# Attention block kernel: output-projection weight split, mask and shift rows of the head tiles, DMA queue for the softmax shift, early load of layer-norm gains, VectorE/GpSimd share of the probability split

A Trainium2 kernel in Tile, reviewed for correctness before it was run.

## The reference

~~~python
import jax, jax.numpy as jnp
from jax import lax
import numpy as np
D_MODEL = 1024
BATCH = 1
SEQ = 1024
DEPTH = 1
CHUNK = 64
N_META = 16
Q_BLOCK = 128
D_CONV = 512
CONV_WIDTH = 31
N_HEADS = 8
QK_NOPE = 64
QK_ROPE = 32
V_HEAD = 64
D_ATTN = N_HEADS * V_HEAD
Q_LORA = 384
KV_LORA = 256
ROPE_THETA = 10000.0
D_MIX = D_CONV + D_ATTN
D_IN = 2 * D_CONV + Q_LORA + KV_LORA + QK_ROPE
D_FF = 2816
FFN_CONV_WIDTH = 3
EPS = 1e-6
NEG = -1e30
kernel_name = 'hymba_conformer_mla_convffn_block'
def rms_norm(x, g):
    xf = x.astype(jnp.float32)
    y = xf * lax.rsqrt(jnp.mean(xf * xf, axis=-1, keepdims=True) + EPS)
    return (y * g.astype(jnp.float32)).astype(x.dtype)
def layer_norm(x, g, b):
    xf = x.astype(jnp.float32)
    mu = jnp.mean(xf, axis=-1, keepdims=True)
    var = jnp.mean(jnp.square(xf - mu), axis=-1, keepdims=True)
    y = (xf - mu) * lax.rsqrt(var + EPS)
    return (y * g.astype(jnp.float32) + b.astype(jnp.float32)).astype(x.dtype)
def causal_depthwise_conv(x, w, b):
    k = w.shape[0]
    y = lax.conv_general_dilated(
        x, w[:, None, :].astype(x.dtype), window_strides=(1,), padding=[(k - 1, 0)],
        dimension_numbers=('NWC', 'WIO', 'NWC'), feature_group_count=x.shape[-1])
    return y + b.astype(x.dtype)
def rope(x, cos, sin):
    half = x.shape[-1] // 2
    x1, x2 = x[..., :half], x[..., half:]
    return jnp.concatenate([x1 * cos - x2 * sin, x2 * cos + x1 * sin], axis=-1)
def block_causal_attention(q, k, v, chunk_id):
    b, l, h, dqk = q.shape
    dv = v.shape[-1]
    nblk = l // Q_BLOCK
    qb = q.reshape(b, nblk, Q_BLOCK, h, dqk).transpose(1, 0, 2, 3, 4)
    cb = chunk_id.reshape(nblk, Q_BLOCK)
    scale = dqk ** -0.5
    def one_block(args):
        qi, ci = args
        s = jnp.einsum('bqhd,bkhd->bhqk', qi, k, preferred_element_type=jnp.float32) * scale
        visible = ci[:, None] >= chunk_id[None, :]
        s = jnp.where(visible[None, None], s, NEG)
        p = jax.nn.softmax(s, axis=-1)
        return jnp.einsum('bhqk,bkhd->bqhd', p.astype(v.dtype), v)
    o = lax.map(one_block, (qb, cb))
    return o.transpose(1, 0, 2, 3, 4).reshape(b, l, h * dv)
def hybrid_layer(h, cos, sin, chunk_id, mix_norm_g, w_in, q_norm_g, w_uq, kv_norm_g, w_ukv,
                 conv_w, conv_b, conv_ln_g, conv_ln_b, conv_out_g, attn_out_g, w_out,
                 ffn_norm_g, w_ffn_up, ffn_conv_w, ffn_conv_b, w_ffn_down):
    b, l, _ = h.shape
    n = rms_norm(h, mix_norm_g)
    z = n @ w_in.astype(h.dtype)
    a, gate, c_q, c_kv, k_r = jnp.split(
        z, [D_CONV, 2 * D_CONV, 2 * D_CONV + Q_LORA, 2 * D_CONV + Q_LORA + KV_LORA], axis=-1)
    u = a * jax.nn.sigmoid(gate)
    u = causal_depthwise_conv(u, conv_w, conv_b)
    u = jax.nn.silu(layer_norm(u, conv_ln_g, conv_ln_b))
    q = (rms_norm(c_q, q_norm_g) @ w_uq.astype(h.dtype)).reshape(b, l, N_HEADS, QK_NOPE + QK_ROPE)
    kv = (rms_norm(c_kv, kv_norm_g) @ w_ukv.astype(h.dtype)).reshape(b, l, N_HEADS, QK_NOPE + V_HEAD)
    q_nope, q_rot = q[..., :QK_NOPE], q[..., QK_NOPE:]
    k_nope, v = kv[..., :QK_NOPE], kv[..., QK_NOPE:]
    q_rot = rope(q_rot, cos[:, None, :], sin[:, None, :])
    k_rot = rope(k_r, cos, sin)
    qf = jnp.concatenate([q_nope, q_rot], axis=-1)
    kf = jnp.concatenate(
        [k_nope, jnp.broadcast_to(k_rot[:, :, None, :], (b, l, N_HEADS, QK_ROPE))], axis=-1)
    o = block_causal_attention(qf, kf, v, chunk_id)
    mix = jnp.concatenate([rms_norm(u, conv_out_g), rms_norm(o, attn_out_g)], axis=-1)
    h = h + mix @ w_out.astype(h.dtype)
    n2 = rms_norm(h, ffn_norm_g)
    up = causal_depthwise_conv(n2 @ w_ffn_up.astype(h.dtype), ffn_conv_w, ffn_conv_b)
    g, val = up[..., :D_FF], up[..., D_FF:]
    return h + (jax.nn.silu(g) * val) @ w_ffn_down.astype(h.dtype)
def setup_inputs(seed: int = 0) -> dict:
    key = jax.random.key(seed)
    ks = jax.random.split(key, 24)
    f32 = jnp.float32
    def nrm(k, shape, scale):
        return jax.random.normal(k, shape, f32) * scale
    def gain(k, shape):
        return 1.0 + 0.02 * jax.random.normal(k, shape, f32)
    L = DEPTH
    return {
        'x': jax.random.normal(ks[0], (BATCH, SEQ, D_MODEL), f32),
        'meta_tokens': nrm(ks[1], (N_META, D_MODEL), 1.0),
        'mix_norm_g': gain(ks[2], (L, D_MODEL)),
        'w_in': nrm(ks[3], (L, D_MODEL, D_IN), D_MODEL ** -0.5),
        'q_norm_g': gain(ks[4], (L, Q_LORA)),
        'w_uq': nrm(ks[5], (L, Q_LORA, N_HEADS * (QK_NOPE + QK_ROPE)), Q_LORA ** -0.5),
        'kv_norm_g': gain(ks[6], (L, KV_LORA)),
        'w_ukv': nrm(ks[7], (L, KV_LORA, N_HEADS * (QK_NOPE + V_HEAD)), KV_LORA ** -0.5),
        'conv_w': nrm(ks[8], (L, CONV_WIDTH, D_CONV), CONV_WIDTH ** -0.5),
        'conv_b': nrm(ks[9], (L, D_CONV), 0.02),
        'conv_ln_g': gain(ks[10], (L, D_CONV)),
        'conv_ln_b': nrm(ks[11], (L, D_CONV), 0.02),
        'conv_out_g': gain(ks[12], (L, D_CONV)),
        'attn_out_g': gain(ks[13], (L, D_ATTN)),
        'w_out': nrm(ks[14], (L, D_MIX, D_MODEL), D_MIX ** -0.5),
        'ffn_norm_g': gain(ks[15], (L, D_MODEL)),
        'w_ffn_up': nrm(ks[16], (L, D_MODEL, 2 * D_FF), D_MODEL ** -0.5),
        'ffn_conv_w': nrm(ks[17], (L, FFN_CONV_WIDTH, 2 * D_FF), FFN_CONV_WIDTH ** -0.5),
        'ffn_conv_b': nrm(ks[18], (L, 2 * D_FF), 0.02),
        'w_ffn_down': nrm(ks[19], (L, D_FF, D_MODEL), D_FF ** -0.5),
        'final_norm_g': gain(ks[20], (D_MODEL,)),
    }
def reference(x, meta_tokens, mix_norm_g, w_in, q_norm_g, w_uq, kv_norm_g, w_ukv,
              conv_w, conv_b, conv_ln_g, conv_ln_b, conv_out_g, attn_out_g, w_out,
              ffn_norm_g, w_ffn_up, ffn_conv_w, ffn_conv_b, w_ffn_down, final_norm_g):
    b, s, d = x.shape
    l_real = N_META + s
    l_pad = ((l_real + Q_BLOCK - 1) // Q_BLOCK) * Q_BLOCK
    meta = jnp.broadcast_to(meta_tokens[None].astype(x.dtype), (b, N_META, d))
    pad = jnp.zeros((b, l_pad - l_real, d), x.dtype)
    h = jnp.concatenate([meta, x, pad], axis=1)
    pos = jnp.arange(l_pad, dtype=jnp.int32)
    chunk_id = jnp.where(pos < N_META, 0, 1 + (pos - N_META) // CHUNK).astype(jnp.int32)
    inv_freq = 1.0 / (ROPE_THETA ** (jnp.arange(0, QK_ROPE, 2, dtype=jnp.float32) / QK_ROPE))
    ang = pos.astype(jnp.float32)[:, None] * inv_freq[None, :]
    cos = jnp.cos(ang).astype(x.dtype)
    sin = jnp.sin(ang).astype(x.dtype)
    for i in range(DEPTH):
        h = hybrid_layer(h, cos, sin, chunk_id, mix_norm_g[i], w_in[i], q_norm_g[i], w_uq[i],
                         kv_norm_g[i], w_ukv[i], conv_w[i], conv_b[i], conv_ln_g[i], conv_ln_b[i],
                         conv_out_g[i], attn_out_g[i], w_out[i], ffn_norm_g[i], w_ffn_up[i],
                         ffn_conv_w[i], ffn_conv_b[i], w_ffn_down[i])
    h = rms_norm(h, final_norm_g)
    return h[:, N_META:N_META + s]
_first_inputs = setup_inputs
def setup_inputs(seed=0):
    import zlib
    import numpy as np
    out = dict(_first_inputs(seed))
    spreads = {}
    factors = {'q_norm_g': 5.335,
     'kv_norm_g': 3.26,
     'conv_b': 2.718,
     'conv_ln_g': 4.178,
     'conv_ln_b': 4.823,
     'conv_out_g': 5.347,
     'attn_out_g': 5.254,
     'ffn_norm_g': 5.017,
     'ffn_conv_b': 5.115,
     'final_norm_g': 2.947}
    for name, (base, spread) in spreads.items():
        noise = np.random.default_rng([zlib.crc32(name.encode()), seed]).standard_normal(out[name].shape)
        drawn = base * np.exp(spread * noise) if base else spread * noise
        out[name] = __import__('jax').numpy.asarray(drawn.astype(out[name].dtype))
    for name, factor in factors.items():
        out[name] = (out[name] * factor).astype(out[name].dtype)
    return out
_narrow_inputs = setup_inputs
def setup_inputs(seed=0):
    out = dict(_narrow_inputs(seed))
    wider = {'conv_ln_g': 3.04, 'conv_out_g': 3.29, 'attn_out_g': 3.32, 'final_norm_g': 3.31}
    for name, times in wider.items():
        mean = out[name].mean()
        out[name] = (mean + times * (out[name] - mean)).astype(out[name].dtype)
    return out
_drawn_inputs = setup_inputs
def setup_inputs(seed=0):
    import zlib
    import numpy as np
    out = dict(_drawn_inputs(seed))
    spreads = {}
    factors = {}
    for name, (base, spread) in spreads.items():
        noise = np.random.default_rng([zlib.crc32(name.encode()), seed]).standard_normal(out[name].shape)
        drawn = base * np.exp(spread * noise) if base else spread * noise
        out[name] = __import__('jax').numpy.asarray(drawn.astype(out[name].dtype))
    for name, factor in factors.items():
        out[name] = (out[name] * factor).astype(out[name].dtype)
    return out
~~~

## The kernel before

This version passed the check below.

Parts that the change does not touch are left out, as marked.

~~~python
from contextlib import ExitStack
import numpy as np
import concourse.bass as bass
import concourse.tile as tile
from concourse import mybir
from concourse.masks import make_identity
from concourse._compat import with_exitstack
F32 = mybir.dt.float32
F32R = mybir.dt.float32r
I32 = mybir.dt.int32
AF = mybir.ActivationFunctionType
ALU = mybir.AluOpType
AX = mybir.AxisListType
PSUM = bass.MemoryType.PSUM
DRAM = bass.MemoryType.DRAM
P = 128
D = 1024
SEQ = 1024
NMETA = 16
T = NMETA + SEQ
TP = T + 16
Q0 = 14
NQ = T - Q0
CHUNK = 64
DC = 512
NTAP = 31
H = 8
DN = 64
DR = 32
DV = 64
QL = 384
KL = 256
FF = 2816
NFF = FF // P
EPS = 1e-6
NEG = -(2.0 ** 100)
SCALE = float((DN + DR) ** -0.5)
ROPE_THETA = 10000.0
NPAGES = 43
KT = [(0, 80)] + [(80 + 128 * i, 128) for i in range(7)] + [(976, 80)]
KG = [(0, 3), (3, 6), (6, 9)]
QT = [(16 + 128 * j, 128) for j in range(8)]
BLK = [(14, 336), (336, 720), (720, 1040)]
UNITS = [
# ... lines 45 to 54 left out
SCH = [(0, 258), (258, 514)]
HALF = 514
# ... lines 57 to 70 left out
NMASK = 19
RM = DN + DR + NMASK
def rope_tables():
    inv_freq = (1.0 / (np.float32(ROPE_THETA) ** (np.arange(0, DR, 2, dtype=np.float32) / np.float32(DR)))).astype(np.float32)
    ang = np.arange(TP, dtype=np.float32)[:, None] * inv_freq[None, :]
    return np.cos(ang).astype(np.float32), np.sin(ang).astype(np.float32)
@with_exitstack
def block_kernel(ctx: ExitStack, tc: tile.TileContext, a: dict, out: bass.AP):
    nc = tc.nc
    V, S, G, PE, SY = nc.vector, nc.scalar, nc.gpsimd, nc.tensor, nc.sync
    cpool = ctx.enter_context(tc.tile_pool(name="consts", bufs=1))
    pages = ctx.enter_context(tc.tile_pool(name="pages", bufs=NPAGES))
    tiny = ctx.enter_context(tc.tile_pool(name="tiny", bufs=16))
    psum = ctx.enter_context(tc.tile_pool(name="psum", bufs=8, space=PSUM))
    dram = ctx.enter_context(tc.tile_pool(name="dram", bufs=1, space=DRAM))
    front = ExitStack()
    small = front.enter_context(tc.tile_pool(name="small", bufs=2))
    make = ExitStack()
    early = make.enter_context(tc.tile_pool(name="early", bufs=3))
# ... lines 90 to 95 left out
    def page(name, shape, dt=F32):
        return pages.tile(shape, dt, name=nm(name), tag="pg")
    def aux(name, shape, dt=F32):
        if not back:
            return page(name, shape, dt)
        return back[0].tile(shape, dt, name=nm(name), tag="aux")
    def halfpage(name, shape):
        return small.tile(shape, F32, name=nm(name), tag="half", bufs=1)
    def ea(name, tag, shape):
        return early.tile(shape, F32, name=nm(name), tag=tag)
    def pb(name, tag, shape, dt=F32):
        return prob[0].tile(shape, dt, name=nm(name), tag=tag, bufs=3 if tag == "p32" else 4)
    def ti(name, n=16):
        return tiny.tile([P, n], F32, name=nm(name), tag="ti")
    def bank(name):
        return psum.tile([P, 512], F32, name=nm(name), tag="b")
    def f(x):
        return x.bitcast(F32)
    ident = cpool.tile([P, P], F32, name="ident")
    make_identity(nc, ident)
    cosq = cpool.tile([P, 9, 16], F32, name="cosq")
    mixT = cpool.tile([P, 8], F32, name="mixT")
    sinq = cpool.tile([P, 9, 16], F32, name="sinq")
    krall = early.tile([P, 9, 2, 16], F32, name="krall", bufs=1)
    G.memset(krall, 0.0)
    latT = cpool.tile([P, 5], F32, name="latT")
    outT = cpool.tile([P, 8], F32, name="outT")
    convw = cpool.tile([P, 4, NTAP + 1], F32, name="convw")
    convc = cpool.tile([P, 4, 15], F32, name="convc")
    ffnw = cpool.tile([P, 2 * NFF, 4], F32, name="ffnw")
    def transpose(dst, src, n):
        PE.transpose(out=dst, in_=src, identity=ident[:n, :n])
    def mm3(ps, terms, first=True, last=True):
        n = len(terms)
        for i, (wh, wl, xh, xl) in enumerate(terms):
            PE.matmul(ps, lhsT=wh, rhs=xh, start=(first and i == 0), stop=False)
            PE.matmul(ps, lhsT=wh, rhs=xl, start=False, stop=False)
            PE.matmul(ps, lhsT=wl, rhs=xh, start=False, stop=(last and i == n - 1))
    def split_ps(hi, lo, ps):
        S.activation(hi, ps, AF.Copy)
        V.tensor_tensor(lo, ps, f(hi), ALU.subtract)
    epst = cpool.tile([P, 1], F32, name="epst")
    G.memset(epst, EPS)
    def rsqrt(r, ss, scale, w, n=P, eps=EPS, root=False, eng=V):
        v, t = ti("v", w)[:n], ti("t", w)[:n]
        if root:
            S.activation(t, ss, AF.Sqrt, scale=scale, bias=epst[:n])
            V.reciprocal(r, t)
        else:
            i = ti("i", w)[:n]
            V.tensor_scalar(v, ss, scale, eps, ALU.mult, ALU.add)
            V.tensor_scalar(i.bitcast(I32), v.bitcast(I32), 1, None, ALU.logical_shift_right)
            V.tensor_scalar(r.bitcast(I32), i.bitcast(I32), -1, 0x5F3759DF, ALU.mult, ALU.add)
        eng.tensor_scalar(v, ss, -0.5 * scale, -0.5 * eps, ALU.mult, ALU.add)
        for _ in range(1 if root else 3):
            if w == 1:
# ... lines 152 to 157 left out
            else:
                eng.tensor_scalar(t, t, 1.5, None, ALU.add)
                eng.tensor_tensor(r, t, r, ALU.mult)
    w_in_k = a["w_in"].rearrange("(k p) c -> p k c", p=P)
    queue, ready = [], {}
    def want(key, src, shape):
        queue.append((key, src, shape))
    for m in range(4):
        want(("g", m), a["w_ag"][4 + m], [P, 8, P])
        want(("a", m), a["w_ag"][m], [P, 8, P])
    for k0 in (0, 3, 6):
        kk = min(3, 8 - k0)
        want(("kv", k0), w_in_k[:, k0:k0 + kk, 2 * DC + QL:], [P, kk, KL + DR])
    for k0 in (0, 2, 4, 6):
        want(("cq", k0), w_in_k[:, k0:k0 + 2, 2 * DC:2 * DC + QL], [P, 2, QL])
        want("uqr", a["w_uqr"].rearrange("(k p) c -> p k c", p=P), [P, 3, 256])
    uqn = a["w_uqn"].rearrange("(k p) c -> p k c", p=P)
# ... lines 175 to 177 left out
    want("uv", a["w_uv"].rearrange("(k p) c -> p k c", p=P), [P, 2, 512])
    for k in range(8):
        want(("out", k), a["w_out"][k * P:(k + 1) * P], [P, D])
    for half in range(2):
        for k in range(NFF):
            want(("down", half, k), a["w_down"][k * P:(k + 1) * P], [P, D])
    at = {key: i for i, (key, _, _) in enumerate(queue)}
    loaded, issued, raws = [0], [0], {}
    def load(upto):
        while loaded[0] < min(upto, len(queue)):
            key, src, shape = queue[loaded[0]]
            loaded[0] += 1
            raws[key] = aux("raw", shape)
            SY.dma_start(out=raws[key], in_=src)
    def fetch(upto, eng=None):
        while issued[0] < min(upto, len(queue)):
            key, src, shape = queue[issued[0]]
            issued[0] += 1
            load(issued[0])
            raw = raws.pop(key)
            wh, wl = page("wh", shape, F32R), page("wl", shape, F32R)
            if key[0] == "out":
                V.tensor_scalar(raw, raw, outT[:, key[1]:key[1] + 1], None, ALU.mult)
            if eng is None:
                S.activation(wh, raw, AF.Copy)
            else:
                eng.tensor_copy(wh, raw)
            G.tensor_tensor(wl, raw, f(wh), ALU.subtract)
            ready[key] = (wh, wl)
    def weight(key, ahead=3):
        fetch(at[key] + 1 + ahead)
        return ready[key]
    def load_x(i):
        pos, n = KT[i]
        xt = page("xt", [P, D])
        if i == 0:
            SY.dma_start(out=xt[:NMETA], in_=a["meta_tokens"])
            SY.dma_start(out=xt[NMETA:80], in_=a["x"][0:64])
        elif i == 8:
            G.memset(xt[64:80], 0.0)
            SY.dma_start(out=xt[:64], in_=a["x"][960:1024])
        else:
            SY.dma_start(out=xt, in_=a["x"][pos - NMETA:pos - NMETA + n])
        return xt
    ACH = [(0, 336), (336, 720), (720, 1040)]
    accs = []
    def glu(m, c, u, ahead=3):
        gh, gl = weight(("g", m), ahead)
        ah, al = weight(("a", m), ahead)
        c0, c1 = ACH[c]
# ... lines 228 to 233 left out
        mm3(pa[:, :w], [(ah[:, k], al[:, k], nH[k][:, c0:c1], nL[k][:, c0:c1]) for k in range(8)])
        return V.tensor_tensor(u[:, 16 + c0:16 + c1], pa[:, :w], sg, ALU.mult).ins
    def glu_page():
        u = page("u", [P, TP])
        G.memset(u[:, :16], 0.0)
        return u
    def conv31(m, u):
        acc = page("acc", [P, NQ])
        accs.append(acc)
        n = NQ // 2
        even, odd = u[:, 0:TP:2], u[:, 1:TP:2]
        y0, y1 = acc[:, 0:NQ:2], acc[:, 1:NQ:2]
        d = halfpage("d", [P, TP // 2 - 1])
        V.tensor_scalar(y1, odd[:, 15:15 + n], convw[:, m, 30:31], convw[:, m, 31:32], ALU.mult, ALU.add)
        for k in range(15):
            V.scalar_tensor_tensor(y1, odd[:, k:k + n], convc[:, m, k:k + 1], y1, ALU.mult, ALU.add)
        V.tensor_tensor(d, even[:, 1:], odd[:, :TP // 2 - 1], ALU.subtract)
        V.tensor_tensor(even, even, odd, ALU.subtract)
        for k in range(16):
            V.scalar_tensor_tensor(y0, even[:, k:k + n], convw[:, m, 2 * k:2 * k + 1], y0 if k else y1, ALU.mult, ALU.add)
# ... lines 254 to 277 left out
    def norm_x(g):
# ... lines 279 to 281 left out
        for j, i in enumerate(range(*KG[g])):
            n = KT[i][1]
            V.tensor_scalar(xns[j][:n], x_tiles[i][:n], r[:n, j:j + 1], None, ALU.mult)
        return xns
    def norm_each(g):
        xns = []
        for i in range(*KG[g]):
# ... lines 289 to 291 left out
            rsqrt(r[:n], ss[:n], 1.0 / D, 1, n, root=True)
            V.tensor_scalar(xn[:n], x_tiles[i][:n], r[:n], None, ALU.mult)
            xns.append(xn)
        return xns
    def transpose_x(g, xns, side=()):
# ... lines 297 to 300 left out
        for k in range(8):
            if g0 == 0:
                nH.append(page("nH", [P, TP], F32R))
                nL.append(page("nL", [P, TP], F32R))
            ps = bank("tp")
            for i in range(g0, g1):
                pos, n = KT[i]
                transpose(ps[:, pos - base:pos - base + n], xns[i - g0][:n, k * P:(k + 1) * P], n)
            hi, lo, gk = nH[k][:, base:end], nL[k][:, base:end], mixT[:, k:k + 1]
            S.activation(hi, ps[:, :end - base], AF.Copy, scale=gk)
            V.scalar_tensor_tensor(lo, ps[:, :end - base], gk, f(hi), ALU.mult, ALU.subtract)
            if k % 2 == 1:
                next(side, None)
    with tc.manual_schedule(engines={mybir.EngineType.DVE, mybir.EngineType.Activation}):
        xns = norm_each(0)
        fetch(1)
        fetch(2, V)
        transpose_x(0, xns)
        for _ in stats_x(1):
# ... lines 320 to 327 left out
        xns = norm_x(2)
        fetch(4)
        glu(0, 1, us[0], 0)
        transpose_x(2, xns)
# ... lines 332 to 355 left out
    def rope(dst, ps, i, n, g):
# ... lines 357 to 362 left out
        V.tensor_tensor(tb[:n, :, 1, :], ps[:, :, 0, :], sb, ALU.mult)
        G.tensor_tensor(dst[:, :, 0, :], ta[:n, :, 0, :], tb[:n, :, 0, :], ALU.subtract)
        G.tensor_tensor(dst[:, :, 1, :], ta[:n, :, 1, :], tb[:n, :, 1, :], ALU.add)
    class Latent:
# ... lines 367 to 371 left out
        def multiply(self, g, odd):
            g0, g1 = KG[g]
            if g == 0:
                self.wh, self.wl = [], []
                for k0 in range(0, 8, self.step):
                    wh, wl = weight((self.name, k0))
                    for j in range(min(self.step, 8 - k0)):
                        self.wh.append(wh[:, j])
                        self.wl.append(wl[:, j])
            ss = ti("ss", 4)
            G.memset(ss, 1.0)
# ... lines 383 to 385 left out
            for i in range(g0, g1):
                pos, n = KT[i]
                ps = bank("pc")
                mm3(ps[:n, :self.tot], [(nH[k][:, pos:pos + n], nL[k][:, pos:pos + n], self.wh[k], self.wl[k]) for k in range(8)])
                cn = ea("cn", "odd" if odd else "even", [P, self.width])
                S.activation(cn[:n], ps[:n, :self.width], AF.Square, accum_out=ss[:n, i - g0:i - g0 + 1])
                if self.extra:
                    S.activation(kr[:n, i - g0], ps[:n, self.width:self.tot].rearrange("p (x c) -> p x c", x=2), AF.Copy)
                cns.append(cn)
                pss.append(ps)
            self.work[g] = ss, cns, pss
            if self.extra:
# ... lines 398 to 402 left out
                G.tensor_tensor(tb[:, :, 1, :], kr[:, :, 0, :], sb, ALU.mult)
                G.tensor_tensor(kr[:, :, 0, :], ta[:, :, 0, :], tb[:, :, 0, :], ALU.subtract)
                G.tensor_tensor(kr[:, :, 1, :], ta[:, :, 1, :], tb[:, :, 1, :], ALU.add)
        def normalize(self, g):
# ... lines 407 to 414 left out
            for i in range(g0, g1):
                pos, n = KT[i]
                S.activation(cns[i - g0][:n], pss[i - g0][:n, :w], AF.Copy, scale=r[:n, i - g0:i - g0 + 1])
            nk = w // P
            for k in range(nk + (1 if self.extra else 0)):
                rows = P if k < nk else DR
                if g == 0:
                    self.cH.append(page(self.name + "H", [rows, TP], F32R))
                    self.cL.append(page(self.name + "L", [rows, TP], F32R))
                pt = bank("tp")
                for i in range(g0, g1):
# ... lines 426 to 429 left out
                if k < nk:
                    gk = latT[:, goff + k:goff + k + 1]
                    S.activation(hi, ps, AF.Copy, scale=gk)
                    V.scalar_tensor_tensor(lo, ps, gk, f(hi), ALU.mult, ALU.subtract)
                else:
                    split_ps(hi, lo, ps)
    lkv, lcq = Latent("kv", KL, 3, DR), Latent("cq", QL, 2, 0)
    kvH, kvL, cqH, cqL = lkv.cH, lkv.cL, lcq.cH, lcq.cL
    rqH, rqL = [], []
# ... lines 439 to 444 left out
            mm3(ps[:n, :256], [(cqH[k][:, pos:pos + n], cqL[k][:, pos:pos + n], wrh[:, k], wrl[:, k]) for k in range(3)])
            rt = ea("rt", "odd" if odd else "even", [P, 256])
            rope(rt[:n].rearrange("p (g x c) -> p g x c", g=H, x=2), ps[:n, :256].rearrange("p (g x c) -> p g x c", g=H, x=2), i, n, H)
            rts.append(rt)
        return rts
    def rot_transpose(g, rts):
        g0, g1 = KG[g]
        base = KT[g0][0]
        end = KT[g1 - 1][0] + KT[g1 - 1][1]
        for q in range(2):
            if g == 0:
                rqH.append(page("rqH", [P, TP], F32R))
                rqL.append(page("rqL", [P, TP], F32R))
            pt = bank("tp")
            for i in range(g0, g1):
                pos, n = KT[i]
                transpose(pt[:, pos - base:pos - base + n], rts[i - g0][:n, q * P:(q + 1) * P], n)
            split_ps(rqH[q][:, base:end], rqL[q][:, base:end], pt[:, :end - base])
    rts = {}
    def rot(g, odd):
        rts[g] = rot_multiply(g, odd)
    steps = [
        lambda: lkv.multiply(0, 0), lambda: lkv.multiply(1, 1), lambda: lkv.normalize(0),
        lambda: lkv.multiply(2, 0), lambda: lkv.normalize(1), lambda: lcq.multiply(0, 1),
        lambda: lkv.normalize(2), lambda: lcq.multiply(1, 0), lambda: lcq.normalize(0),
        lambda: lcq.multiply(2, 1), lambda: lcq.normalize(1), lambda: rot(0, 0),
        lambda: lcq.normalize(2), lambda: rot(1, 1), lambda: rot_transpose(0, rts[0]),
        lambda: rot(2, 0), lambda: rot_transpose(1, rts[1]),
    ]
    for i, step in enumerate(steps):
        if i in (1, 2, 7):
            glu3((1, 2, 7).index(i))
        step()
    qmask_d = dram.tile([NMASK, TP], F32, name="qmask_d")
    kmask_d = dram.tile([NMASK + 1, TP], F32, name="kmask_d")
    SY.dma_start(out=qmask_d, in_=a["qmask"])
    SY.dma_start(out=kmask_d, in_=a["kmask"])
    qh_d = dram.tile([H, DN + DR, T], F32, name="qh_d")
    ql_d = dram.tile([H, DN + DR, T], F32, name="ql_d")
    kh_d = dram.tile([H, DN, TP], F32, name="kh_d")
    kl_d = dram.tile([H, DN, TP], F32, name="kl_d")
    krh_d = dram.tile([DR, TP], F32, name="krh_d")
    krl_d = dram.tile([DR, TP], F32, name="krl_d")
    SY.dma_start(out=krh_d, in_=f(kvH[2]))
    SY.dma_start(out=krl_d, in_=f(kvL[2]))
    mix_a_pages, mix_b_pages = {}, {}
    def mix_page(pages_, t, name):
        j = t // 2
        if j not in pages_:
            pages_[j] = page(name, [P, 2, DC] if t < 8 else [2, 1, DC])
        return pages_[j]
    def mixa(t):
        return mix_page(mix_a_pages, t, "mixa")[:P if t < 8 else 2, t % 2]
    def mixb(t):
        return mix_page(mix_b_pages, t, "mixb")[:P if t < 8 else 2, t % 2]
    first = []
    def load_head(h):
        qh, ql = page("qh", [RM + 1, TP], F32R), page("ql", [DN + DR, TP], F32R)
        kh, kl = page("kh", [RM + 1, TP], F32R), page("kl", [DN + DR, TP], F32R)
        for t in (qh, ql, kh, kl):
            G.memset(f(t)[:1, Q0:Q0 + 1], 0.0)
        if h < 2:
            s0, r0 = slice(h * DN, (h + 1) * DN), slice(h * DR, (h + 1) * DR)
            (sqh, sql), (skh, skl) = first
            SY.dma_start(out=f(qh)[:DN, Q0:T], in_=f(sqh)[s0, Q0:T])
            SY.dma_start(out=f(qh)[DN:DN + DR, Q0:T], in_=f(rqH[0])[r0, Q0:T])
            SY.dma_start(out=f(kh)[:DN], in_=f(skh)[s0])
        else:
            SY.dma_start(out=f(qh)[:DN + DR, Q0:T], in_=qh_d[h, :, Q0:T])
            SY.dma_start(out=f(kh)[:DN], in_=kh_d[h])
        SY.dma_start(out=f(kh)[DN:DN + DR], in_=krh_d)
        SY.dma_start(out=f(qh)[DN + DR:RM, Q0:T], in_=qmask_d[:, Q0:T])
        SY.dma_start(out=f(kh)[DN + DR:RM + 1], in_=kmask_d)
        if h < 2:
            SY.dma_start(out=f(ql)[:DN, Q0:T], in_=f(sql)[s0, Q0:T])
            SY.dma_start(out=f(ql)[DN:, Q0:T], in_=f(rqL[0])[r0, Q0:T])
            SY.dma_start(out=f(kl)[:DN], in_=f(skl)[s0])
        else:
            SY.dma_start(out=f(ql)[:, Q0:T], in_=ql_d[h, :, Q0:T])
            SY.dma_start(out=f(kl)[:DN], in_=kl_d[h])
        SY.dma_start(out=f(kl)[DN:], in_=krl_d)
        return qh, ql, kh, kl
    def spill_rotary():
        for h in range(2, H):
            q, r0 = h // 4, slice((h % 4) * DR, (h % 4 + 1) * DR)
            SY.dma_start(out=qh_d[h, DN:, Q0:T], in_=f(rqH[q])[r0, Q0:T])
            SY.dma_start(out=ql_d[h, DN:, Q0:T], in_=f(rqL[q])[r0, Q0:T])
    anchor = [None]
    def max_pass(tiles):
        qh, ql, kh, kl = tiles
        mp = ti("mp", 27)
        G.memset(mp, -1e38)
        for j in range(9):
            if j < 8:
                q, keys = 16 + 128 * j, 144 + 128 * j
                n = P
            else:
                q, keys, n = Q0, NMETA, 2
            npc = -(-keys // 512)
            step = -(-keys // (2 * npc)) * 2
            for pc in range(npc):
                k0, k1 = pc * step, min(keys, (pc + 1) * step)
                ps = bank("smax")
                PE.matmul(ps[:, :k1 - k0], lhsT=qh[:RM, q:q + P], rhs=kh[:RM, k0:k1], start=True, stop=True)
                anchor[0] = V.tensor_reduce(mp[:n, 3 * j + pc:3 * j + pc + 1], ps[:n, :k1 - k0], AX.X, ALU.max).ins
                yield
        m = ti("m", 9)
        V.tensor_reduce(m, mp.rearrange("p (j c) -> p j c", c=3), AX.X, ALU.max)
        pt = bank("mt")
        PE.transpose(out=pt[:9, :P], in_=m, identity=ident)
        mr = small.tile([9, P], F32R, name=nm("mr"), tag="mr")
        S.activation(mr, pt[:9, :P], AF.Copy, scale=-1.0)
        SY.dma_start(out=f(qh)[RM:RM + 1, 16:T], in_=f(mr)[:8])
        shifts.append(SY.dma_start(out=f(qh)[RM:RM + 1, Q0:16], in_=f(mr)[8:9, :2]).ins)
    stream = [(h, i, c0, c1) for h in range(H) for i in range(9) for c0, c1 in UNITS[i]]
    LAST = (2, 5, 8)
    accb, oTs, probs = {}, {}, {}
    def score(u):
        h, i, c0, c1 = u
        qh, ql, kh, kl = slots[h]
        pos, n = KT[i]
        w = c1 - c0
        R = DN + DR
        ps = bank("st")
        PE.matmul(ps[:n, :w], lhsT=kh[:RM + 1, pos:pos + n], rhs=qh[:RM + 1, c0:c1], start=True, stop=False)
        PE.matmul(ps[:n, :w], lhsT=kh[:R, pos:pos + n], rhs=ql[:R, c0:c1], start=False, stop=False)
        PE.matmul(ps[:n, :w], lhsT=kl[:R, pos:pos + n], rhs=qh[:R, c0:c1], start=False, stop=True)
        p32 = pb("p32", "p32", [P, w])
        S.activation(p32[:n], ps[:n, :w], AF.Exp, scale=SCALE)
        ph = pb("ph", "ph", [P, w], F32R)
        turn[0] += 1
        if h == H - 1 and turn[0] % 2 == 0:
            V.tensor_copy(ph[:n], p32[:n])
        else:
            S.activation(ph[:n], p32[:n], AF.Copy)
        pl = pb("pl", "pl", [P, w], F32R)
        (V if turn[0] % PLV[h] == 0 else G).tensor_tensor(pl[:n], p32[:n], f(ph)[:n], ALU.subtract)
        probs[u] = ph, pl
    turn = [0]
    PLV = [4, 4, 4, 3, 3, 2, 2, 2]
    def weigh(u):
        h, i, c0, c1 = u
        ph, pl = probs.pop(u)
        n = KT[i][1]
        w = c1 - c0
        vh, vl = vH[i // 2][:n, i % 2, h], vL[i // 2][:n, i % 2, h]
        for b, (lo, hi) in enumerate(BLK):
            q0, q1 = max(lo, c0), min(hi, c1)
            if q0 >= q1:
                continue
            if i == 0:
                accb[h, b] = bank("acc")
            dst = accb[h, b][:DV + 1, q0 - lo:q1 - lo]
            qs = slice(q0 - c0, q1 - c0)
            PE.matmul(dst, lhsT=vh, rhs=ph[:n, qs], start=(i == 0), stop=False)
            PE.matmul(dst, lhsT=vl, rhs=ph[:n, qs], start=False, stop=False)
            PE.matmul(dst, lhsT=vh, rhs=pl[:n, qs], start=False, stop=(i == LAST[b]))
            if i == LAST[b]:
                if b == 0:
                    oTs[h] = page("oT", [DV + 1, TP])
                S.activation(oTs[h][:, lo:hi], accb[h, b][:DV + 1, :hi - lo], AF.Copy)
    def collect(h):
        oT = oTs.pop(h)
        for t0, t1 in ((0, 4), (4, 8), (8, 9)):
            pt = bank("ot")
            pv = pt.rearrange("p (t d) -> p t d", d=P)
            for t in range(t0, t1):
                q, n = (16 + 128 * t, P) if t < 8 else (Q0, 2)
                transpose(pv[:n, t - t0, :DV + 1], oT[:, q:q + n], DV + 1)
            n = P if t0 < 8 else 2
# ... lines 615 to 620 left out
    def pair(pr):
        for kind in ((1, 0) if pr == 0 else (0, 1)):
            if kind == 0:
                wh, wl = weight(("uqn", pr // 2), 1)
                o = (pr % 2) * P
                terms = [(wh[:, k, o:o + P], wl[:, k, o:o + P], cqH[k], cqL[k]) for k in range(3)]
                chunks = [(14, 356), (356, 698), (698, 1040)]
            else:
                wh, wl = weight("uk", 1)
                o = pr * P
                terms = [(wh[:, k, o:o + P], wl[:, k, o:o + P], kvH[k], kvL[k]) for k in range(2)]
                chunks = [(0, 352), (352, 704), (704, 1056)]
            sh, sl = page("sh", [P, TP], F32R), page("sl", [P, TP], F32R)
            for c0, c1 in chunks:
                ps = bank("pq")
                mm3(ps[:, :c1 - c0], [(w0, w1, xh[:, c0:c1], xl[:, c0:c1]) for w0, w1, xh, xl in terms])
                split_ps(sh[:, c0:c1], sl[:, c0:c1], ps[:, :c1 - c0])
                yield
            if pr == 0:
                first.insert(0, (sh, sl))
            elif pr == 3:
                late.append((kind, sh, sl))
            else:
                spill(pr, kind, sh, sl)
    late, shifts = [], []
    def spill(pr, kind, sh, sl):
        for j in range(2):
            h, rows = 2 * pr + j, slice(j * DN, (j + 1) * DN)
            if kind == 0:
                SY.dma_start(out=qh_d[h, :DN, Q0:T], in_=f(sh)[rows, Q0:T])
                SY.dma_start(out=ql_d[h, :DN, Q0:T], in_=f(sl)[rows, Q0:T])
            else:
                SY.dma_start(out=kh_d[h], in_=f(sh)[rows])
                SY.dma_start(out=kl_d[h], in_=f(sl)[rows])
    order = [8, 0, 1, 2, 3, 4, 5, 6, 7]
    def conv_branch():
        lng = page("lng", [P, D])
        SY.dma_start(out=lng[:, :DC], in_=a["conv_ln_g"].partition_broadcast(P))
        SY.dma_start(out=lng[:, DC:], in_=a["conv_ln_b"].partition_broadcast(P))
        mv, rv = ti("mv", 18), ti("rv", 9)
        mvv = mv.rearrange("p (t c) -> p t c", c=2)
        G.memset(mv, 1.0)
        for t in order:
            q, n = (2 + 128 * t, P) if t < 8 else (0, 2)
            y = mixa(t)
            pt = bank("ut")
            for c in range(4):
                transpose(pt[:n, c * P:(c + 1) * P], accs[c][:, q:q + n], P)
            st = ti("st", 6)
            V.bn_stats(st[:n], pt[:n])
            V.bn_aggr(mvv[:n, t], st[:n])
            V.scalar_tensor_tensor(y, pt[:n], mvv[:n, t, 0:1], lng[:n, :DC], ALU.subtract, ALU.mult)
            yield
        rsqrt(rv, mvv[:, :, 1], 1.0, 9)
        yield
        for t in order:
            n = P if t < 8 else 2
            y = mixa(t)
            V.scalar_tensor_tensor(y, y, rv[:n, t:t + 1], lng[:n, DC:], ALU.mult, ALU.add)
            th = page("th", [P, DC])
            S.activation(th[:n], y, AF.Tanh, scale=0.5)
            V.scalar_tensor_tensor(y, th[:n], 1.0, y, ALU.add, ALU.mult)
            yield
    h_d = dram.tile([SEQ, D], F32, name="h_d")
# ... lines 685 to 699 left out
    LOW = 32
    ra, rb = ti("ra", 9), ti("rb", 9)
    def branch_norm(r, mix, eps):
        ss = ti("ss", 9)
        G.memset(ss, 1.0)
        for t in order:
            n = P if t < 8 else 2
            j = halfpage("junk", [P, DC])
            S.activation(j[:n], mix(t), AF.Square, accum_out=ss[:n, t:t + 1])
        rsqrt(r, ss, 1.0 / DC, 9, eps=eps)
    xs, bf = {}, {}
    zero = cpool.tile([P, 4, 2], F32, name="zero")
# ... lines 712 to 720 left out
    def spread_first(c, o, n, pvs):
# ... lines 722 to 725 left out
        for g, name in enumerate(("B11", "B21")):
            put(c, name, cols, pvs[g])
            S.activation(bf[c][g][:, :, cols], pvs[g], AF.Copy)
    def spread_second(c, o, n, b12, b22):
        cols = slice(o, o + n)
        b11, b21 = (b[:, :, cols] for b in bf[c])
        ta, tb = page("ta", [P, 2, 4, P]), page("tb", [P, 2, 4, P])
        t1, t2, t3, t4 = (x[:, j, :, :n] for x in (ta, tb) for j in range(2))
        V.tensor_tensor(t1, b12, b11, ALU.subtract)
        V.tensor_tensor(t2, b22, t1, ALU.subtract)
        put(c, "B22", cols, b22)
        G.tensor_tensor(t3, t2, b11, ALU.subtract)
        G.tensor_tensor(t4, b21, t2, ALU.subtract)
        for name, x in (("T1", t1), ("T2", t2), ("T3", t3), ("T4", t4)):
            put(c, name, cols, x)
    def load_up(m):
        raw = aux("raw", [P, 8, P])
        SY.dma_start(out=raw, in_=a["w_up"][m])
        return raw
    def up_weights(i, raws_):
        ra_, rb_ = raws_
# ... lines 747 to 749 left out
        W = {}
# ... lines 751 to 754 left out
        yield W
        V.tensor_tensor(s3, a11, a21, ALU.subtract)
        make("S3", s3)
        yield W
        V.tensor_tensor(s1, a21, a22, ALU.add)
        make("S1", s1)
        yield W
        V.tensor_tensor(s2, s1, a11, ALU.subtract)
        make("S2", s2)
        yield W
# ... lines 765 to 767 left out
        yield W
        V.tensor_tensor(s4, a12, s2, ALU.subtract)
        make("S4", s4)
        yield W
    class Pairs:
        def __init__(self, W, rows, c, step=lambda: None, early=False):
            self.W, self.rows, self.c, self.step, self.early = W, rows, c, step, early
            self.w = SCH[c][1] - SCH[c][0]
# ... lines 776 to 795 left out
        def mid(self):
# ... lines 797 to 801 left out
            self.product(self.b1, "S2", "T2", False)
            S.activation(self.u2, self.b1[:, :w], AF.Copy)
            V.tensor_tensor(self.u3, self.b3[:, :w], self.u2, ALU.add)
            V.tensor_tensor(self.rows[1][:, self.second], self.b4[:, skip:w], self.u3[:, skip:], ALU.add)
# ... lines 806 to 813 left out
    def project(t, g):
        m = mixes.pop((t, g))
        pss = [bank("po") for _ in range(2)]
        for hf in range(2):
            cs = slice(hf * 512, hf * 512 + 512)
            ws = [weight(("out", k), 0) for k in range(4 * g, 4 * g + 4)]
            if t < 8:
                mm3(pss[hf], [(m[:, 0, k], m[:, 1, k], wh[:, cs], wl[:, cs]) for k, (wh, wl) in enumerate(ws)])
            else:
                for k, w in enumerate(ws):
# ... lines 824 to 834 left out
    def add_branch(t, q, n, ht, pss, r):
        for hf in range(2):
            cs = slice(hf * 512, hf * 512 + 512)
            V.scalar_tensor_tensor(ht[:n, cs], pss[hf][:n], r[:n, t:t + 1], ht[:n, cs], ALU.mult, ALU.add)
            if t == 8:
                lo = page("lo", [n, 512])
                S.activation(lo, pss[hf][LOW:LOW + n], AF.Copy)
                V.scalar_tensor_tensor(ht[:n, cs], lo, r[:n, t:t + 1], ht[:n, cs], ALU.mult, ALU.add)
    def ffn_norm(t, q, n, ht):
# ... lines 844 to 875 left out
    for pr in (2, 3):
        for j, _ in enumerate(pair(pr)):
            next(fill, None)
            if pr == 3 and j % 2 == 0:
                next(fill, None)
    wvh, wvl = weight("uv", 0)
    vH, vL = [], []
    for i in range(9):
        if i == 3:
            next(fill, None)
        pos, n = KT[i]
        j = i % 2
# ... lines 888 to 902 left out
        pass
    make.close()
    prob.append(front.enter_context(tc.tile_pool(name="prob", bufs=4)))
    LAG = 4
    side = conv_branch()
    SIDE = [10 + 3 * i for i in range(10)] + [40 + 4 * i for i in range(10)]
    fill = iter(())
    for g in range(len(stream) + LAG):
        if g < len(stream):
            u = stream[g]
            h = u[0]
            if g == 0 or stream[g - 1][0] != h:
                if g == 0:
                    with tc.issue_after(shifts[0]):
                        for kind, sh, sl in late:
                            spill(3, kind, sh, sl)
                        slots[2] = load_head(2)
                elif h + 2 < H:
                    slots[h + 2] = load_head(h + 2)
                fill = max_pass(slots[h + 1]) if h + 1 < H else iter(())
                if h >= 5:
                    fetch(at[("out", 0)] + (2, 5, 8)[h - 5], V)
            score(u)
            next(fill, None)
            next(fill, None)
            if g in SIDE:
                with tc.issue_after(anchor[0]):
                    next(side, None)
        if g >= LAG:
            u = stream[g - LAG]
            weigh(u)
            if g - LAG + 1 == len(stream):
                for _ in side:
                    pass
                front_half = []
                for t in (8, 0):
                    mix_part(t, 0)
                    front_half.append((residual(t), project(t, 0)))
                branch_norm(ra, mixa, 4 * EPS)
            if g - LAG + 1 == len(stream) or stream[g - LAG + 1][0] != u[0]:
                slots.pop(u[0])
                collect(u[0])
    branch_norm(rb, mixb, EPS)
    front.close()
    back.append(ctx.enter_context(tc.tile_pool(name="aux", bufs=6)))
    ffng = page("ffng", [P, D])
    SY.dma_start(out=ffng, in_=a["ffn_norm_g"].partition_broadcast(P))
    mix_part(8, 1)
    mix_part(0, 1)
# ... lines 952 to 957 left out
    gated_d = dram.tile([NFF, P, SEQ], F32, name="gated_d")
# ... lines 959 to 983 left out
    def conv3(m, row):
        tg = page("tg", [P, SEQ])
        S.activation(tg, row[:, 2:2 + SEQ], AF.Identity, scale=ffnw[:, m, 2:3], bias=ffnw[:, m, 3:4])
        V.scalar_tensor_tensor(tg, row[:, 1:1 + SEQ], ffnw[:, m, 1:2], tg, ALU.mult, ALU.add)
        V.scalar_tensor_tensor(tg, row[:, 0:SEQ], ffnw[:, m, 0:1], tg, ALU.mult, ALU.add)
        return tg
    gps = {}
    def gate_split(half, k):
        gp = page("gp", [P, 2, 512], F32R)
        src = page("gt", [P, 512])
        SY.dma_start(out=src, in_=gated_d[k][:, half * 512:half * 512 + 512])
        S.activation(gp[:, 0], src, AF.Copy)
        V.tensor_tensor(gp[:, 1], src, f(gp)[:, 0], ALU.subtract)
        gps[half, k] = gp
    W = [None] * NFF
# ... lines 999 to 1016 left out
    for n in range(2 * NFF):
# ... lines 1018 to 1023 left out
        if n == 2 * NFF - 2:
            fetch(at["down", 0, 0] + 1)
            for s in range(2):
                gate_split(0, s)
# ... lines 1028 to 1035 left out
    fg = page("fg", [P, D])
    SY.dma_start(out=fg, in_=a["final_norm_g"].partition_broadcast(P))
    dsteps = [(half, k) for half in range(2) for k in range(NFF)]
    def down(ps, half, t, c0, c1, k0, k1, first, last):
        ts_ = slice(t * P, (t + 1) * P)
        terms = []
        for k in range(k0, k1):
            (wh, wl), gp = ready["down", half, k], gps[half, k]
            terms.append((gp[:, 0, ts_], gp[:, 1, ts_], wh[:, c0:c1], wl[:, c0:c1]))
        mm3(ps[:, :c1 - c0], terms, first, last)
    ENDK = 4
# ... lines 1047 to 1118 left out
def kernel(**inputs):
# ... lines 1120 to 1123 left out
    aps = {k: nc.dram_tensor(k, v.shape, mybir.dt.from_np(v.dtype), kind="ExternalInput").ap() for k, v in arrays.items()}
    out = nc.dram_tensor("out", (SEQ, D), F32, kind="ExternalOutput").ap()
# ... lines 1126 to 1130 left out
~~~

## The change

The change takes work off engines and queues that are busy during attention. The `out` weights are scaled and split in two steps, a scaled Copy on ScalarE and one fused multiply-subtract on VectorE. The softmax shift rows go out on the ScalarE DMA queue, so they no longer sit behind head loads on SyncE. The query mask grows to 20 rows with a zero row so that its load spreads over more DMA engines, the layer-norm gains load right after the latent steps, and GpSimd takes three quarters of the low-part subtractions for every head.

~~~diff
--- before.py
+++ after.py
@@ -195,16 +195,19 @@
             issued[0] += 1
             load(issued[0])
             raw = raws.pop(key)
             wh, wl = page("wh", shape, F32R), page("wl", shape, F32R)
+            ready[key] = (wh, wl)
             if key[0] == "out":
-                V.tensor_scalar(raw, raw, outT[:, key[1]:key[1] + 1], None, ALU.mult)
+                g = outT[:, key[1]:key[1] + 1]
+                S.activation(wh, raw, AF.Copy, scale=g)
+                V.scalar_tensor_tensor(wl, raw, g, f(wh), ALU.mult, ALU.subtract)
+                continue
             if eng is None:
                 S.activation(wh, raw, AF.Copy)
             else:
                 eng.tensor_copy(wh, raw)
             G.tensor_tensor(wl, raw, f(wh), ALU.subtract)
-            ready[key] = (wh, wl)
     def weight(key, ahead=3):
         fetch(at[key] + 1 + ahead)
         return ready[key]
     def load_x(i):
@@ -462,8 +465,11 @@
             split_ps(rqH[q][:, base:end], rqL[q][:, base:end], pt[:, :end - base])
     rts = {}
     def rot(g, odd):
         rts[g] = rot_multiply(g, odd)
+    lng = page("lng", [P, D])
+    zrow = page("zrow", [1, TP])
+    G.memset(zrow, 0.0)
     steps = [
         lambda: lkv.multiply(0, 0), lambda: lkv.multiply(1, 1), lambda: lkv.normalize(0),
         lambda: lkv.multiply(2, 0), lambda: lkv.normalize(1), lambda: lcq.multiply(0, 1),
         lambda: lkv.normalize(2), lambda: lcq.multiply(1, 0), lambda: lcq.normalize(0),
@@ -474,11 +480,14 @@
     for i, step in enumerate(steps):
         if i in (1, 2, 7):
             glu3((1, 2, 7).index(i))
         step()
-    qmask_d = dram.tile([NMASK, TP], F32, name="qmask_d")
+    SY.dma_start(out=lng[:, :DC], in_=a["conv_ln_g"].partition_broadcast(P))
+    SY.dma_start(out=lng[:, DC:], in_=a["conv_ln_b"].partition_broadcast(P))
+    qmask_d = dram.tile([NMASK + 1, TP], F32, name="qmask_d")
     kmask_d = dram.tile([NMASK + 1, TP], F32, name="kmask_d")
-    SY.dma_start(out=qmask_d, in_=a["qmask"])
+    SY.dma_start(out=qmask_d[:NMASK], in_=a["qmask"])
+    SY.dma_start(out=qmask_d[NMASK:], in_=zrow)
     SY.dma_start(out=kmask_d, in_=a["kmask"])
     qh_d = dram.tile([H, DN + DR, T], F32, name="qh_d")
     ql_d = dram.tile([H, DN + DR, T], F32, name="ql_d")
     kh_d = dram.tile([H, DN, TP], F32, name="kh_d")
@@ -512,9 +521,9 @@
         else:
             SY.dma_start(out=f(qh)[:DN + DR, Q0:T], in_=qh_d[h, :, Q0:T])
             SY.dma_start(out=f(kh)[:DN], in_=kh_d[h])
         SY.dma_start(out=f(kh)[DN:DN + DR], in_=krh_d)
-        SY.dma_start(out=f(qh)[DN + DR:RM, Q0:T], in_=qmask_d[:, Q0:T])
+        SY.dma_start(out=f(qh)[DN + DR:RM + 1, Q0:T], in_=qmask_d[:, Q0:T])
         SY.dma_start(out=f(kh)[DN + DR:RM + 1], in_=kmask_d)
         if h < 2:
             SY.dma_start(out=f(ql)[:DN, Q0:T], in_=f(sql)[s0, Q0:T])
             SY.dma_start(out=f(ql)[DN:, Q0:T], in_=f(rqL[0])[r0, Q0:T])
@@ -553,10 +562,10 @@
         pt = bank("mt")
         PE.transpose(out=pt[:9, :P], in_=m, identity=ident)
         mr = small.tile([9, P], F32R, name=nm("mr"), tag="mr")
         S.activation(mr, pt[:9, :P], AF.Copy, scale=-1.0)
-        SY.dma_start(out=f(qh)[RM:RM + 1, 16:T], in_=f(mr)[:8])
-        shifts.append(SY.dma_start(out=f(qh)[RM:RM + 1, Q0:16], in_=f(mr)[8:9, :2]).ins)
+        S.dma_start(out=f(qh)[RM:RM + 1, 16:T], in_=f(mr)[:8])
+        shifts.append(S.dma_start(out=f(qh)[RM:RM + 1, Q0:16], in_=f(mr)[8:9, :2]).ins)
     stream = [(h, i, c0, c1) for h in range(H) for i in range(9) for c0, c1 in UNITS[i]]
     LAST = (2, 5, 8)
     accb, oTs, probs = {}, {}, {}
     def score(u):
@@ -580,9 +589,9 @@
         pl = pb("pl", "pl", [P, w], F32R)
         (V if turn[0] % PLV[h] == 0 else G).tensor_tensor(pl[:n], p32[:n], f(ph)[:n], ALU.subtract)
         probs[u] = ph, pl
     turn = [0]
-    PLV = [4, 4, 4, 3, 3, 2, 2, 2]
+    PLV = [4, 4, 4, 4, 4, 4, 4, 4]
     def weigh(u):
         h, i, c0, c1 = u
         ph, pl = probs.pop(u)
         n = KT[i][1]
@@ -653,11 +662,8 @@
                 SY.dma_start(out=kh_d[h], in_=f(sh)[rows])
                 SY.dma_start(out=kl_d[h], in_=f(sl)[rows])
     order = [8, 0, 1, 2, 3, 4, 5, 6, 7]
     def conv_branch():
-        lng = page("lng", [P, D])
-        SY.dma_start(out=lng[:, :DC], in_=a["conv_ln_g"].partition_broadcast(P))
-        SY.dma_start(out=lng[:, DC:], in_=a["conv_ln_b"].partition_broadcast(P))
         mv, rv = ti("mv", 18), ti("rv", 9)
         mvv = mv.rearrange("p (t c) -> p t c", c=2)
         G.memset(mv, 1.0)
         for t in order:
@@ -920,9 +926,9 @@
                 elif h + 2 < H:
                     slots[h + 2] = load_head(h + 2)
                 fill = max_pass(slots[h + 1]) if h + 1 < H else iter(())
                 if h >= 5:
-                    fetch(at[("out", 0)] + (2, 5, 8)[h - 5], V)
+                    fetch(at[("out", 0)] + (2, 5, 8)[h - 5])
             score(u)
             next(fill, None)
             next(fill, None)
             if g in SIDE:
~~~

## The check

The check is the build for the chip, then a run in the instruction-level simulator with its race detector on. The run must end, and the outputs must be finite and agree with the reference within bounds. The ways it can end:

A. it passes
B. a data race: two accesses to the same memory (SBUF, PSUM or DRAM) that nothing orders, a PSUM bank conflict among them
C. a semaphore race: a wait that different increments can meet, or an increment or clear that is not ordered with a wait and can change what the wait sees
D. deadlock or hang: instructions wait on each other for ever, whether the build finds the cycle, the simulator stops, or the run times out
E. NaN or inf turns up in an output or on the way
F. wrong values: finite, but they differ from the reference by more than the check allows
G. a read of memory that was never written or still holds another tile's data, or an access out of bounds
H. the build refuses the kernel: no space, an operand or instruction that the hardware rules do not allow, or a check of the builder such as low-precision accumulation
I. the chip stops the program with an error

## The review, before the run

**Shift row of `qh` (riskiest change).** Row `RM` = 64+32+19 = 115 now has two writers.
- The load `out=f(qh)[DN + DR:RM + 1, Q0:T]` runs on SyncE and writes zeros there. The two `S.dma_start` calls then write the negated maxima from the ScalarE queue.
- Queue order no longer separates them, so it must be a semaphore. The regions overlap in one tile, so Tile records the write-after-write.
- A data chain orders them too. The max matmuls read `qh[:RM]`, including rows written by that same mask DMA, and `tensor_reduce`, the transpose, `mr` and the shift follow.
- The zeros therefore cannot land after the shift. `score` reads `qh[:RM + 1]` after both shift DMAs, which cover 14..16 and 16..1040.

**Shapes.** `qmask_d` is [20, TP]. Rows 0..18 come from `a["qmask"]` and row 19 from `zrow` [1, TP]. The destination rows 96..115 are 20 and the columns 14..1040 are 1026 on both sides. Both parts of the DRAM tile are written before any head reads it. The max pass still contracts only `:RM`, so the zero row changes no maximum.

**`tc.issue_after(shifts[0])`.** `shifts[0]` is now a ScalarE instruction. The block traces only SyncE DMAs and GpSimd memsets, so it no longer adds any edge. The edge was NoSync and protected no data. `spill(3, ...)` and `load_head(2)` keep their tracked dependencies through `qh_d`, `kh_d` and the pages. The shift no longer sits behind head loads in SyncE's queue, because the shift left that queue.

**ScalarE blocked by its own DMA.** The shift waits for `mr`, written just before it on the same engine, and for the head load, which the max matmuls already needed. No cycle forms.

**Page slots (43).** This is the place that deserves the least trust.
- `zrow` takes a page during the latent steps, where pressure is high: 16 for `nH`/`nL`, 8 for the cq weights, 6 for `kvH`/`kvL`, prefetched weights and `accs`. Its only reader is a DMA that needs no page and is ready after the memset. SyncE can run it whenever a weight load is waiting, so it cannot close a cycle.
- `lng` takes its slot at its first DMA, after the steps, and keeps it until the convolution branch ends. Before, it started at g = 10, so only the interval in between is new.
- First pair and heads 0 and 1: accs 4, last u 1, kv 4, cq 6, rq 4, weights up to 8, sh/sl 4, heads 8, `lng` 1. That is 40, plus a raw page or two that free themselves.
- Building v: accs 4, kv 4, uv 2, heads 8, late 4, v 10, `lng` 1, which is 33.
- g = 0: accs 4, heads 12, late 4, v 10, `lng` 1, which is 31.
- From g = 10 on, the count equals the old version's. The out weights use the same raw, wh, wl order as before.

Some lines of this interval are not shown, so a small chance of a build-time slot deadlock remains.

**`out` weights.** `wh` is the rounded raw·g, and `wl` is raw·g minus `wh`, computed in fp32. `mixT` and `latT` already use this pattern for the activations. `raw` is no longer modified in place, and both readers are tracked. All three SBUF operands start at partition 0. Setting `ready[key]` earlier only moves a Python assignment, and the `continue` skips the generic split correctly.

**`lng` closure.** `conv_branch` reads the outer `lng`. Two DMAs fill both halves, and VectorE waits for them.

**`PLV`.** This only moves subtractions between VectorE and GpSimd. All operands are in SBUF, so GpSimd is legal, and the buffer counts for `p32`, `ph` and `pl` stay as they were.

**PSUM.** Bank use is unchanged.

Chances: A 86%, B 2%, C 2%, D 5%, E 1%, F 1%, G 1%, H 2%, I 0%.
Forecast: A

## The result

The version passed the check. It also gave the right result on a Trainium2 chip.

## Which parts matter

Each of these was run through the same check:

- the change without its part at lines 478 to 480 (from `qmask_d = dram.tile([NMASK, TP], F32, name="qmask_d")`) of the kernel before: was refused by the build ("AssertionError: in_.size() = 19494, out.size() = 20520 in_.shape = (19, 1026), out.shape = (20, 1026) /   line 1130, in kernel: block_kernel(tc, aps, out) /   line 874, in block_kernel: slots[0], slots[1] = load_head(0), load_head(1)")
- the change without its part at lines 516 to 558 (from `SY.dma_start(out=f(qh)[DN + DR:RM, Q0:T], in_=qmask_d[:, Q0:T])`) of the kernel before: was refused by the build ("AssertionError: in_.size() = 20520, out.size() = 19494 in_.shape = (20, 1026), out.shape = (19, 1026) /   line 1133, in kernel: block_kernel(tc, aps, out) /   line 877, in block_kernel: slots[0], slots[1] = load_head(0), load_head(1)")
- the change without its part at lines 657 to 924 (from `lng = page("lng", [P, D])`) of the kernel before: passed the check

## Why

**Row `RM` of `qh`.** `RM` is 64 + 32 + 19 = 115. SyncE writes zeros there with `out=f(qh)[DN + DR:RM + 1, Q0:T]`, and the ScalarE queue later writes the shift with `S.dma_start(out=f(qh)[RM:RM + 1, 16:T], in_=f(mr)[:8])` and its partner for columns 14 and 15.

Two things order them. Both write the same bytes of one tile, so Tile tracks write after write. The shift data also depends on the mask load: the max matmuls read `qh[:RM, q:q + P]`, which includes rows 96 to 114 from that same DMA. Their maxima pass through `tensor_reduce`, the transpose and `mr` before any shift leaves.

The Trainium skill, "DMA: Bandwidth & Descriptors", says that one queue does not order the writes of two DMAs and that the completion semaphore is the ordering an author has, so a shared queue would not have kept these writes apart. In the old kernel the mask load ended at row 114, so the two did not overlap. If the zeros could land last, `score`, which contracts `qh[:RM + 1]`, would lose the shift. That case was not run.

**The row count must change in two places.** `qmask_d` grows to `NMASK + 1` rows, and the destination in `load_head` grows with it. Each half alone was refused by the build. Those runs undid neighbouring lines as well, but the messages name the mismatch of the shapes. With the old DRAM tile the tool reported "in_.shape = (19, 1026), out.shape = (20, 1026)". With the old load it reported "in_.size() = 20520, out.size() = 19494". The new DRAM row is filled from `zrow`; without that DMA the head load would read memory never written, which was not run.

**The queue of the shift.** `shifts[0]` now belongs to ScalarE, while the block under `tc.issue_after(shifts[0])` traces only SyncE DMAs and GpSimd memsets. The edge therefore binds nothing any more. In code order the shift stands before `slots[2] = load_head(2)`. The new loads may need pages, and waiting for them can stall SyncE, but the shift no longer sits on that queue. On ScalarE the data it waits for is `mr` and the earlier head load, behind whatever stands before it on that engine. A version with the shift back on SyncE and all else kept was not run: the run that reverted it also reverted the mask load and stopped at the shape check.

**Output weights.** `S.activation(wh, raw, AF.Copy, scale=g)` rounds the product, and `V.scalar_tensor_tensor(wl, raw, g, f(wh), ALU.mult, ALU.subtract)` takes the same product minus the rounded part. The old code formed raw times g in place and split that, so the pair carries the same sum up to rounding. `transpose_x` and `normalize` already use this pattern.

Moving `ready[key] = (wh, wl)` above the branch is required. Left at the end, the `continue` would skip it, and `weight` would find no entry for an `out` key. That slip was not run.

**Pages.** `zrow` takes a slot at its memset before the steps. `lng` takes one only at its first DMA, after them. The build finds slot deadlocks, and it found none among the 43 pages.

The run without the part at lines 657 to 924 kept the early `lng` and added the old one inside `conv_branch`. It also passed, so one more `lng` load and page did no harm there. The restored `V` argument in that run does nothing, because every key fetched there is an `out` key and takes the new branch.

**What stays open.** How close the page pool comes to its limit is not shown, since several allocations lie in lines left out. The `PLV` values and the new weight split were never varied alone. No run gives a time, so any gain in speed is not settled.

## On a chip

The version also gave the right result on a Trainium2 chip, so values there are settled for that run. Whether 20 mask rows help is a timing matter that no run shows. By the rule in the Trainium skill, "DMA: Bandwidth & Descriptors", 19 rows allow only one DMA engine and 20 rows allow ten.

## The review in hindsight

The forecast was right. The deciding step was the data chain for row 115: "The max matmuls read `qh[:RM]`, including rows written by that same mask DMA". It rests on a dependency that holds on any queue; the words "Queue order no longer separates them" credited the queue with an order that it does not give. The count "The destination rows 96..115 are 20" is exactly the match that the two refused partial versions broke.

The review also saw that the `tc.issue_after(shifts[0])` edge became empty and checked that no data rested on it. It placed the slot of `lng` at the first DMA and not at the `page` call.

Two points were thin. "Setting `ready[key]` earlier only moves a Python assignment" is true but passes over why the move is needed: the new `continue` would otherwise leave `ready` without the `out` keys. The claim that "SyncE can run it whenever a weight load is waiting" rests on Tile's freedom to move ready work such as the `zrow` DMA ahead of loads that stand earlier in the code, which the review did not state. One page held through the steps would have been the safer count.

## What to carry to other kernels

When a DMA moves to another queue, look for a data dependency or a tracked overlap that makes it wait for the earlier DMA's completion semaphore; by the Trainium skill, "DMA: Bandwidth & Descriptors", the queue itself does not order the writes of two DMAs. When a row is added to a staged table, change the DRAM tile and every load from it together; here either half alone was refused by the build. Check also what an ordering edge still binds once its anchor sits on another engine.
